# Reordering the start-up weight loads and the matmul schedule of the trunk kernel, with four-bank products in the first and output projections

A Trainium2 kernel in Tile, reviewed for correctness before it was run.

## The reference

~~~python
import jax, jax.numpy as jnp
from jax import lax
import numpy as np
D_MODEL = 2048
BATCH = 1
SEQ = 256
DEPTH = 1
DEC_BATCH = 8
DEC_SEQ = 4
PAST_LEN = 2048
PAGE_SIZE = 128
D_MIX = D_MODEL
D_CONV = D_MIX // 2
N_CONV_HEADS = 4
D_POOL = D_MIX - D_CONV
N_POOL_GROUPS = 4
POOL_GROUP_W = D_POOL // N_POOL_GROUPS
POOL_WINDOWS = (2, 4, 8, 16)
POOL_MAX = 16
CONV_W = 31
D_FF = 4 * D_MODEL
D_IN = 2 * D_CONV + D_POOL
EPS = 1e-6
kernel_name = "hymba_style_conformer_conv_multiscale_pool_decoder_step"
def rmsnorm(x, g):
    xf = x.astype(jnp.float32)
    y = xf * lax.rsqrt(jnp.mean(xf * xf, axis=-1, keepdims=True) + EPS)
    return (y * g.astype(jnp.float32)).astype(x.dtype)
def layernorm(x, g, b):
    xf = x.astype(jnp.float32)
    mu = jnp.mean(xf, axis=-1, keepdims=True)
    var = jnp.mean(jnp.square(xf - mu), axis=-1, keepdims=True)
    y = (xf - mu) * lax.rsqrt(var + EPS)
    return (y * g.astype(jnp.float32) + b.astype(jnp.float32)).astype(x.dtype)
def depthwise_causal_conv(u_ext, w, b):
    c = u_ext.shape[-1]
    y = lax.conv_general_dilated(
        u_ext, w[:, None, :].astype(u_ext.dtype), window_strides=(1,), padding="VALID",
        dimension_numbers=("NWC", "WIO", "NWC"), feature_group_count=c)
    return y + b
def multiscale_pool(z_ext, pos0):
    bsz, L, _ = z_ext.shape
    H = POOL_MAX - 1
    T = L - H
    zf = z_ext.astype(jnp.float32).reshape(bsz, L, N_POOL_GROUPS, POOL_GROUP_W)
    cs = jnp.concatenate([jnp.zeros_like(zf[:, :1]), jnp.cumsum(zf, axis=1)], axis=1)
    win = jnp.array(POOL_WINDOWS, dtype=jnp.int32)
    hi = H + 1 + jnp.arange(T, dtype=jnp.int32)
    lo = hi[:, None] - win[None, :]
    g_idx = jnp.arange(N_POOL_GROUPS)[None, :]
    s = cs[:, hi] - cs[:, lo, g_idx]
    pos = pos0 + jnp.arange(T, dtype=jnp.int32)
    cnt = jnp.minimum(win[None, :], pos[:, None] + 1).astype(jnp.float32)
    d = s / cnt[None, :, :, None] - zf[:, H:]
    return d.astype(z_ext.dtype)
def trunk_layer(x, hist_conv, hist_pool, pos0, norm1_g, w_in, b_in, conv_w, conv_b,
                ln_g, ln_b, pool_w, pool_scale, w_out, norm2_g, w_ff1, w_ff2):
    bsz, T, _ = x.shape
    h = rmsnorm(x, norm1_g)
    proj = jnp.einsum("btd,de->bte", h, w_in) + b_in
    a, gate, z = proj[..., :D_CONV], proj[..., D_CONV:2 * D_CONV], proj[..., 2 * D_CONV:]
    u = a * jax.nn.sigmoid(gate)
    u_ext = jnp.concatenate([hist_conv.astype(u.dtype), u], axis=1)
    c = jax.nn.silu(layernorm(depthwise_causal_conv(u_ext, conv_w, conv_b), ln_g, ln_b))
    z_ext = jnp.concatenate([hist_pool.astype(z.dtype), z], axis=1)
    d = multiscale_pool(z_ext, pos0)
    p = jnp.einsum("btgc,gce->btge", d, pool_w).reshape(bsz, T, D_POOL) * pool_scale
    mix = jnp.concatenate([c, p], axis=-1)
    x = x + jnp.einsum("btm,md->btd", mix, w_out)
    h2 = rmsnorm(x, norm2_g)
    f = jnp.square(jax.nn.relu(jnp.einsum("btd,df->btf", h2, w_ff1)))
    x = x + jnp.einsum("btf,fd->btd", f, w_ff2)
    return x, u_ext[:, -(CONV_W - 1):], z_ext[:, -(POOL_MAX - 1):]
def setup_inputs(seed: int = 0) -> dict:
    key = jax.random.key(seed)
    ks = jax.random.split(key, 20)
    n = jax.random.normal
    f32 = jnp.float32
    return {
        "x_prompt": n(ks[0], (BATCH, SEQ, D_MODEL), f32),
        "x_sample": n(ks[1], (DEC_BATCH, DEC_SEQ, D_MODEL), f32),
        "state_conv": 0.5 * n(ks[2], (DEPTH, DEC_BATCH, CONV_W - 1, D_CONV), f32),
        "state_pool": n(ks[3], (DEPTH, DEC_BATCH, POOL_MAX - 1, D_POOL), f32),
        "norm1_g": 1.0 + 0.02 * n(ks[4], (DEPTH, D_MODEL), f32),
        "w_in": n(ks[5], (DEPTH, D_MODEL, D_IN), f32) * D_MODEL ** -0.5,
        "b_in": 0.02 * n(ks[6], (DEPTH, D_IN), f32),
        "conv_w": n(ks[7], (DEPTH, CONV_W, D_CONV), f32) * CONV_W ** -0.5,
        "conv_b": 0.02 * n(ks[8], (DEPTH, D_CONV), f32),
        "ln_g": 1.0 + 0.02 * n(ks[9], (DEPTH, D_CONV), f32),
        "ln_b": 0.02 * n(ks[10], (DEPTH, D_CONV), f32),
        "pool_w": n(ks[11], (DEPTH, N_POOL_GROUPS, POOL_GROUP_W, POOL_GROUP_W), f32) * POOL_GROUP_W ** -0.5,
        "pool_scale": 1.0 + 0.1 * n(ks[12], (DEPTH, D_POOL), f32),
        "w_out": n(ks[13], (DEPTH, D_MIX, D_MODEL), f32) * D_MIX ** -0.5,
        "norm2_g": 1.0 + 0.02 * n(ks[14], (DEPTH, D_MODEL), f32),
        "w_ff1": n(ks[15], (DEPTH, D_MODEL, D_FF), f32) * D_MODEL ** -0.5,
        "w_ff2": n(ks[16], (DEPTH, D_FF, D_MODEL), f32) * D_FF ** -0.5,
        "norm_f": 1.0 + 0.02 * n(ks[17], (D_MODEL,), f32),
    }
def reference(x_prompt, x_sample, state_conv, state_pool, norm1_g, w_in, b_in, conv_w, conv_b,
              ln_g, ln_b, pool_w, pool_scale, w_out, norm2_g, w_ff1, w_ff2, norm_f):
    xp, xs = x_prompt, x_sample
    conv_p, pool_p, conv_s, pool_s = [], [], [], []
    zc = jnp.zeros((BATCH, CONV_W - 1, D_CONV), x_prompt.dtype)
    zp = jnp.zeros((BATCH, POOL_MAX - 1, D_POOL), x_prompt.dtype)
    for l in range(DEPTH):
        params = (norm1_g[l], w_in[l], b_in[l], conv_w[l], conv_b[l], ln_g[l], ln_b[l],
                  pool_w[l], pool_scale[l], w_out[l], norm2_g[l], w_ff1[l], w_ff2[l])
        xp, cp, pp = trunk_layer(xp, zc, zp, 0, *params)
        xs, cs_, ps_ = trunk_layer(xs, state_conv[l], state_pool[l], PAST_LEN, *params)
        conv_p.append(cp); pool_p.append(pp); conv_s.append(cs_); pool_s.append(ps_)
    y_prompt = rmsnorm(xp, norm_f)
    y_sample = rmsnorm(xs, norm_f)
    new_conv_prompt = jnp.stack(conv_p, axis=0)
    new_pool_prompt = jnp.stack(pool_p, axis=0)
    new_conv_sample = jnp.stack(conv_s, axis=0)
    new_pool_sample = jnp.stack(pool_s, axis=0)
    return (y_prompt, y_sample, new_conv_prompt, new_pool_prompt, new_conv_sample, new_pool_sample)
_drawn_inputs = setup_inputs
def setup_inputs(seed=0):
    import zlib
    import numpy as np
    out = dict(_drawn_inputs(seed))
    spreads = {}
    factors = {'conv_b': 3.792, 'ln_g': 6.448, 'ln_b': 7.948, 'norm2_g': 3.435, 'norm_f': 2.812}
    for name, (base, spread) in spreads.items():
        noise = np.random.default_rng([zlib.crc32(name.encode()), seed]).standard_normal(out[name].shape)
        drawn = base * np.exp(spread * noise) if base else spread * noise
        out[name] = __import__('jax').numpy.asarray(drawn.astype(out[name].dtype))
    for name, factor in factors.items():
        out[name] = (out[name] * factor).astype(out[name].dtype)
    return out
~~~

## The kernel before

This version passed the check below.

~~~python
import itertools
from types import SimpleNamespace
from contextlib import ExitStack, contextmanager, nullcontext
import concourse.bass as bass
import concourse.tile as tile
from concourse import mybir
from concourse._compat import with_exitstack
from concourse.masks import make_identity
F32 = mybir.dt.float32
F32R = mybir.dt.float32r
AF = mybir.ActivationFunctionType
ALU = mybir.AluOpType
AX = mybir.AxisListType
PSUM = bass.MemoryType.PSUM
P = 128
D = 2048
SEQ = 256
NB, NS = 8, 4
T = SEQ + NB * NS
TB = T // 3
DC = DP = 1024
DFF = 8192
CW = 31
CH = CW - 1
PH = 15
POOL_MAX = 16
EPS = 1e-6
KT = D // P
N8 = DC // P
WINDOWS = (2, 4, 8, 16)
FCH = 2048
US = CH + NS
UO = CH + SEQ
UL = UO + NB * US
ZS = PH + NS
ZO = PH + SEQ
ZL = ZO + NB * ZS
LATER = 1000000
GROUPS = (3, 2, 1, 0)
SEQUENCE = [(_s[0], int(_s[1])) for _s in "c0 c1 c2 c3 c4 p3 c5 p2 P3 c6 p1 P2 p0 c7 P1 P0".split()]
TURNS = ("c4", "c5", "c6", "c7")
def weight_blocks():
    yield "pool_w", 0, (0, P)
    for kind, i in SEQUENCE:
        if kind != "P":
            cols = (i * P, DC + i * P) if kind == "c" else (2 * DC + 2 * i * P, 2 * DC + (2 * i + 1) * P)
            for r in range(0, D, 1024):
                yield "w_in", r, cols
    for r in (DC, 0):
        for c in range(0, D, 256):
            yield "w_out", r, (c, c + P)
    for ch in range(0, DFF, FCH):
        for c in range(ch, ch + FCH, 256):
            for r in range(0, D, 1024):
                yield "w_ff1", r, (c, c + P)
        for c in range(0, D, 256):
            for r in range(ch, ch + FCH, 1024):
                yield "w_ff2", r, (c, c + P)
TURN = "110100" * 4 + "01" * 6 + "1100" * 3
WAYS = {"c2": "GVGV", "c3": "GDGG", "c4": "GDGD", "p3": "GDDG", "c5": "GDGD", "c": "GGGV", "p": "GVVG", "w": "GG", "ff": "VV"}
VEC = (("norm1_g", 16), ("b_in", 24), ("conv_b", 8), ("ln_g", 8), ("ln_b", 8), ("pool_scale", 8), ("norm2_g", 16), ("norm_f", 16))
OFF, NV = {}, 0
for _k, _n in VEC:
    OFF[_k] = NV
    NV += _n
NG = VEC[0][1]
CWO = NV
NV += N8 * CW
@with_exitstack
def trunk_kernel(ctx: ExitStack, tc: tile.TileContext, io):
    nc = tc.nc
    const = ctx.enter_context(tc.tile_pool(name="const", bufs=1))
    rowp = ctx.enter_context(tc.tile_pool(name="rowp", bufs=2))
    wraw = ctx.enter_context(tc.tile_pool(name="wraw", bufs=6))
    wspl = ctx.enter_context(tc.tile_pool(name="wspl", bufs=5))
    actp = ctx.enter_context(tc.tile_pool(name="actp", bufs=8))
    tmpp = ctx.enter_context(tc.tile_pool(name="tmpp", bufs=8))
    prdp = ctx.enter_context(tc.tile_pool(name="prdp", bufs=2))
    acc = ctx.enter_context(tc.tile_pool(name="acc", bufs=2, space=PSUM))
    cvp = ctx.enter_context(tc.tile_pool(name="cvp", bufs=2, space=PSUM))
    msp = ctx.enter_context(tc.tile_pool(name="msp", bufs=1, space=PSUM))
    seen = {}
    def nm(s):
        seen[s] = seen.get(s, 0) + 1
        return f"{s}{seen[s]}"
    @contextmanager
    def later(by=LATER):
        tc.cur_priority += by
        yield
        tc.cur_priority -= by
    def row(name):
        return rowp.tile([P, T], F32, name=nm(name), tag="row")
    def rows(t):
        return t[:, 1:3, :], t[:, 0:4:3, :]
    def act2(name, **kw):
        return rows(actp.tile([P, 4, T], F32R, name=nm(name), **(kw or {"tag": "act"})))
    def tmp(name, n=T, tag="tmp", bufs=2):
        return tmpp.tile([P, n], F32, name=nm(name), tag=tag, bufs=bufs)
    def ms(name):
        return msp.tile([P, 2, 512], F32, name=nm(name), tag="ms")
    def f32(t):
        return t.bitcast(F32)
    def both(r):
        return r[:, None, :T].to_broadcast([P, 2, T])
    def samples(ap, n):
        return ap.rearrange("p (b t) -> p b t", t=n)
    vec = const.tile([P, NV], F32, name="vec")
    xT = const.tile([P, KT, T], F32, name="xT")
    u_all = const.tile([P, N8, UL], F32, name="u_all")
    zp = ctx.enter_context(tc.tile_pool(name="zp", bufs=1))
    z_all = zp.tile([P, N8, ZL], F32, name="z_all", tag="z")
    def v(key, j):
        return vec[:, OFF[key] + j : OFF[key] + j + 1]
    def raw_tile():
        return wraw.tile([P, 4, 256], F32, name=nm("wr"), tag="wr")
    blocks = iter(range(5, io["w"].shape[0]))
    def load():
        src, raw = io["w"][next(blocks)], []
        for h in range(2):
            raw.append((raw_tile(), src[:, 4 * h : 4 * h + 4, :]))
            nc.sync.dma_start(*raw[-1])
        return raw
    def load_pool(g):
        raw, src = raw_tile(), io["w"][0]
        nc.sync.dma_start(raw[:, 0:2, :], src[:, 2 * g : 2 * g + 2, :])
        return raw
    raws = []
    def by_pair(t):
        return t[:].rearrange("p (i k) c -> p i k c", i=2)
    def first_weights(k, n, queue):
        if k % 2 == 0:
            raws.append(by_pair(raw_tile()))
        src = io["w"][1 + k // 8 : 4 + k // 8 : 2].rearrange("b p k c -> p b k c")
        queue.dma_start(raws[-1][:, :, k % 2 : k % 2 + n, :], src[:, :, k % 8 : k % 8 + n, :])
    def first_x(k, n):
        nc.sync.dma_start(xT[:, k : k + n, :], io["xT"][:, k : k + n, :])
    FIRST = [(0, 1), (1, 1)] + [(k, 2) for k in range(2, KT, 2)]
    for k in range(2):
        first_weights(k, 1, nc.scalar)
    nc.sync.dma_start(vec[:, 0:NG], io["vec"][:, 0:NG])
    for k, n in FIRST[:6]:
        first_x(k, n)
        if k > 1:
            first_weights(k, n, nc.sync)
    ones = const.tile([P, P], F32, name="ones")
    nc.vector.memset(ones, 1.0 / DC)
    few = const.tile([P, 1], F32, name="few")
    def load_table(func, src):
        nc.scalar.activation(few[: src.shape[0], :], src, func)
    load_table(AF.Sqrt, ones[:, 0:1])
    warm = ms("warm")
    for j in range(9):
        nc.tensor.matmul(warm[:, 0, 0:P], ones, ones, start=True, stop=True)
    ident = const.tile([TB, TB], F32, name="ident", padded_shape=[TB, TB + 40])
    make_identity(nc, ident)
    rcnt = const.tile([P, 2 * POOL_MAX - 3], F32, name="rcnt")
    for w in WINDOWS:
        for t in range(w - 1):
            nc.gpsimd.memset(rcnt[:, w - 2 + t : w - 1 + t], w / (t + 1))
    nc.gpsimd.memset(u_all[:, :, 0:CH], 0.0)
    means = const.tile([P, P], F32R, name="means")
    nc.vector.tensor_scalar(means, ones, DC / D, None, op0=ALU.mult)
    cst = const.tile([P, 32], F32, name="cst")
    eps, mean_d = cst[:, 0:1], cst[:, 1:2]
    nc.vector.memset(eps, EPS)
    nc.vector.memset(mean_d, 1.0 / D)
    def inverse_root(mean, root, y, out):
        nc.vector.reciprocal(y, root)
        nc.vector.scalar_tensor_tensor(out=root, in0=mean, scalar=EPS, in1=y, op0=ALU.add, op1=ALU.mult)
        nc.vector.scalar_tensor_tensor(out=root, in0=root, scalar=-0.5, in1=y, op0=ALU.mult, op1=ALU.mult)
        nc.vector.scalar_tensor_tensor(out=out, in0=root, scalar=1.5, in1=y, op0=ALU.add, op1=ALU.mult)
    def rsqrt_sums(parts, scale, after=None):
        pq = ms("pt")
        pt = pq[:, 0, :]
        for n, t in enumerate(parts):
            for j in range(3):
                last = mm(pt[:TB, j : j + 1], t[:, j * TB : (j + 1) * TB], ones[:, 0:1], start=n + j == 0, stop=n == len(parts) - 1 and j == 2)
        st = const.tile([TB, 12], F32, name=nm("st"))
        s = [st[:, 3 * j : 3 * j + 3] for j in range(4)]
        nc.vector.tensor_scalar(s[0], pt[:TB, 0:3], scale * DC, EPS, op0=ALU.mult, op1=ALU.add)
        nc.scalar.activation(s[1], s[0], AF.Sqrt)
        if after is not None:
            load_table(after, s[1][:, 0:1])
        nc.vector.reciprocal(s[2], s[1])
        nc.vector.tensor_tensor(s[3], s[2], s[2], op=ALU.mult)
        nc.vector.scalar_tensor_tensor(out=s[3], in0=s[3], scalar=-0.5, in1=s[0], op0=ALU.mult, op1=ALU.mult)
        nc.vector.scalar_tensor_tensor(out=s[2], in0=s[3], scalar=1.5, in1=s[2], op0=ALU.add, op1=ALU.mult)
        return s[2], pq[:, 1, :T], last
    def spread(sums):
        s, pr, _ = sums
        for j in range(3):
            last = mm(pr[:, j * TB : (j + 1) * TB], s[:, j : j + 1].to_broadcast([TB, P]), ident, start=j == 0, stop=j == 2)
        return pr, last
    turns = {}
    def split_part(raw, src, hi, lo, way):
        nc.scalar.copy(hi, raw)
        if way == "D":
            nc.scalar.activation(lo, f32(hi), AF.Copy, scale=-1.0)
            nc.gpsimd.dma_start(lo, src, accum_op=ALU.add)
        elif way == "V":
            nc.vector.tensor_tensor(lo, raw, f32(hi), op=ALU.subtract)
        else:
            for j in range(0, raw.shape[1], 2):
                nc.gpsimd.tensor_tensor(lo[:, j : j + 2, :], raw[:, j : j + 2, :], f32(hi[:, j : j + 2, :]), op=ALU.subtract)
    def spl():
        return [wspl.tile([P, 4, 256], F32R, name=nm("w" + part), tag="w" + part) for part in ("hi", "lo")]
    def columns(hi, lo, k, m):
        return hi[:, k, m * P : (m + 1) * P], lo[:, k, m * P : (m + 1) * P]
    def split(halves, stage="ff"):
        parts = []
        for raw, src in halves:
            turns[stage] = turns.get(stage, -1) + 1
            parts.append(spl())
            ways = WAYS.get(stage) or WAYS[stage[0]]
            split_part(raw, src, *parts[-1], ways[turns[stage] % len(ways)])
        return lambda k, m: columns(*parts[k // 4], k % 4, m)
    chain = []
    def mm(*args, **kw):
        with tc.issue_after(chain[-1]) if chain else nullcontext():
            last = nc.tensor.matmul(*args, **kw)
        if chain:
            chain[0] = last.ins
        return last
    def gemm(banks, rhs, m_outer=False, between={}, classes=""):
        n = len(rhs)
        gets = ready.pop(0)
        units = [(k, 2) for k in range(0, n, 2)]
        if len(banks) == 4:
            units[:1] = [(0, 1), (1, 1)]
        pairs = [(k, width, m) for k, width in units for m in range(len(banks))]
        if m_outer:
            pairs.sort(key=lambda p: p[2])
        parts = {1: ((0, 0, 0), (0, 0, 1), (0, 1, 0)), 2: ((0, 0, 0), (1, 0, 0), (0, 1, 0), (1, 1, 0), (1, 0, 1), (0, 0, 1))}
        todo, begins = [], {}
        for k, width, m in pairs:
            if m == 0:
                begins[len(todo)] = k
            todo += [(k + d, m, w, x) for d, w, x in parts[width]]
        head = todo[: len(classes)]
        for j, c in enumerate(classes):
            todo[j] = next(p for p in head if (p[0] + p[3]) % 2 == int(c))
            head.remove(todo[j])
        ends = {m: [f(j for j, p in enumerate(todo) if p[1] == m) for f in (min, max)] for m in range(len(banks))}
        for j, (k, m, w, x) in enumerate(todo):
            if begins.get(j) in between:
                between[begins[j]]()
            last = mm(banks[m][:, :T], gets[k // 8](k % 8, m)[w], rhs[k][x], start=j == ends[m][0], stop=j == ends[m][1])
        ready.extend(itertools.islice(weights, 1))
        return last.ins
    def bank2():
        return acc.tile([P, 2, 512], F32, name=nm("ac"), tag="ac")
    def each(bk):
        return [bk[:, m, :] for m in range(2)]
    def halves(x2):
        return [(x2[0][:, m, :], x2[1][:, m, :]) for m in range(2)]
    hx, firsts = [], []
    def first_split(k0, n):
        for k in range(k0, k0 + n):
            if k % 2 == 0:
                hx.extend(halves(act2("hx")))
            hh, hl = hx[k]
            if k == 0:
                nc.vector.tensor_scalar(hh, xT[:, k, :], v("norm1_g", k), None, op0=ALU.mult)
            else:
                nc.scalar.activation(hh, xT[:, k, :], AF.Copy, scale=v("norm1_g", k))
            nc.vector.scalar_tensor_tensor(out=hl, in0=xT[:, k, :], scalar=v("norm1_g", k), in1=f32(hh), op0=ALU.mult, op1=ALU.subtract)
        if k0 % 2 == 0:
            firsts.append([by_pair(t) for t in spl()])
        at = slice(k0 % 2, k0 % 2 + n)
        raw, hi, lo = (t[:, :, at, :] for t in (raws[k0 // 2], *firsts[k0 // 2]))
        split_part(raw, None, hi, lo, "V")
    for j, (k, n) in enumerate(FIRST):
        if j >= 6:
            first_x(k, n)
            first_weights(k, n, nc.sync)
        first_split(k, n)
    nc.sync.dma_start(vec[:, NG:NV], io["vec"][:, NG:NV])
    korder = [2 * g + m for g in GROUPS for m in range(2)]
    def pool_weights(g):
        raw, (hi, lo) = load_pool(g), spl()
        split_part(raw[:, 0:2, :], None, hi[:, 0:2, :], lo[:, 0:2, :], "V")
        return lambda k, m: columns(hi, lo, k, m)
    def weight_groups():
        yield [lambda k, m, h=h: [t[:, m // 2, k % 2, m % 2 * P : (m % 2 + 1) * P] for t in firsts[4 * h + k // 2]] for h in range(2)]
        for kind, i in SEQUENCE[2:]:
            yield [pool_weights(i)] if kind == "P" else [split(load(), f"{kind}{i}") for _ in range(2)]
        for j in range(8):
            get = split(load(), f"w{j}")
            yield [lambda k, m, get=get: get(korder[k], m)]
        for _ in range(8):
            yield [split(load())]
        for _ in range(2 * DFF // 256):
            yield [split(load()) for _ in range(2)]
    weights = weight_groups()
    ready = [next(weights)]
    scratch = z_all[:].rearrange("p k t -> p (k t)")[:, 0 : 5 * 2 * T].rearrange("p (n k t) -> p n k t", n=5, t=T)
    tot = [scratch[:, 0], scratch[:, 1]]
    def squares():
        nc.scalar.copy(scratch[:, :, :, 0:1], f32(firsts[2][0])[:, 1, 1, 0:10].rearrange("p (n k t) -> p n k t", n=5, t=1))
        for q in range(8):
            xq = xT[:, 2 * q : 2 * q + 2, :]
            a = q // 4
            dst = scratch[:, 2 + q % 3] if q % 4 else tot[a]
            nc.scalar.activation(dst, xq, AF.Square)
            if q % 4:
                nc.vector.tensor_tensor(tot[a], tot[a], dst, op=ALU.add)
        nc.vector.tensor_tensor(tot[0], tot[0], tot[1], op=ALU.add)
        nc.vector.tensor_tensor(tot[0][:, 0, :], tot[0][:, 0, :], tot[0][:, 1, :], op=ALU.add)
        return [tot[0][:, 0, :]]
    rb = row("rb")
    cs, pcs = [], []
    sum_c = tmpp.tile([P, 2, T], F32, name="sum_c", tag="ag2", bufs=2)
    def history(i):
        nc.sync.dma_start(u_all[:, i, UO:UL], io["hist_c"][:, i, :])
    def conv_products(i, **kw):
        history(i)
        banks = each(bank2())
        gemm(banks, hx, **kw)
        return banks
    def conv_pair(i, banks):
        up = u_all[:, i, 0:UO]
        us = samples(u_all[:, i, UO:UL], US)
        ta, gate = [b[:, :T] for b in banks]
        for b in (gate, ta):
            nc.vector.tensor_tensor(b, b, rb, op=ALU.mult)
        tg = tmpp.tile([P, 2, T], F32, name=nm("tg"), tag="ag", bufs=2)[:, 0, :]
        nc.scalar.activation(tg, gate, AF.Sigmoid, bias=v("b_in", 8 + i))
        if i == N8 - 1:
            load_table(AF.Sqrt, tg[:, 0:1])
        for out, a, b in ((up[:, CH:UO], ta[:, :SEQ], tg[:, :SEQ]), (us[:, :, CH:US], samples(ta[:, SEQ:T], NS), samples(tg[:, SEQ:T], NS))):
            nc.vector.scalar_tensor_tensor(out=out, in0=a, scalar=v("b_in", i), in1=b, op0=ALU.add, op1=ALU.mult)
        if i % 2 == 0:
            cs.append(actp.tile([P, 2, T], F32, name=nm("c"), tag="c", bufs=4))
        c = cs[i // 2][:, i % 2, :]
        with later():
            if i % 2 == 0:
                pcs.append(cvp.tile([P, 2, SEQ], F32, name=nm("pc"), tag="cv"))
            pc = pcs[i // 2][:, i % 2, :]
            cwv = vec[:, CWO + i * CW : CWO + (i + 1) * CW]
            nc.scalar.activation(pc, up[:, 0:SEQ], AF.Identity, bias=v("conv_b", i), scale=cwv[:, 0:1])
            for w in range(1, CW):
                dst = pc if w < CW - 1 else c[:, 0:SEQ]
                nc.vector.scalar_tensor_tensor(out=dst, in0=up[:, w : w + SEQ], scalar=cwv[:, w : w + 1], in1=pc, op0=ALU.mult, op1=ALU.add)
            prd = prdp.tile([P, NB, NS, CW + 1], F32, name=nm("prd"), tag="prd")
            nc.scalar.activation(prd[:, :, :, CW], ones[:, 0 : NB * NS].rearrange("p (b t) -> p b t", t=NS), AF.Identity, bias=v("conv_b", i), scale=0.0)
            for t in range(NS):
                nc.gpsimd.tensor_tensor(prd[:, :, t, 0:CW], us[:, :, t : t + CW], cwv[:, None, :].to_broadcast([P, NB, CW]), op=ALU.mult)
            cso = c[:, SEQ:T]
            nc.vector.tensor_reduce(samples(cso, NS), prd, axis=AX.X, op=ALU.add)
            if i % 2 and 1 < i < N8 - 1:
                for m in range(2):
                    nc.gpsimd.tensor_tensor(sum_c[:, m, :], (cs[0] if i == 3 else sum_c)[:, m, :], cs[i // 2][:, m, :], op=ALU.add)
            if i == N8 - 2:
                for part in (sum_c[:, 1, :], c):
                    nc.gpsimd.tensor_tensor(sum_c[:, 0, :], sum_c[:, 0, :], part, op=ALU.add)
    dd = {}
    def pool_group(g):
        nc.sync.dma_start(z_all[:, 2 * g : 2 * g + 2, ZO:ZL], io["hist_p"][:, 2 * g : 2 * g + 2, :])
        bk = bank2()
        gemm(each(bk), hx)
        z = z_all[:, 2 * g : 2 * g + 2, :]
        tz = tmpp.tile([P, 2, T], F32, name=nm("tz"), tag="ag", bufs=2)
        nc.vector.tensor_tensor(tz, bk[:, :, :T], both(rb), op=ALU.mult)
        for m in range(2):
            b_in = v("b_in", 16 + 2 * g + m)
            nc.scalar.activation(z[:, m, PH:ZO], tz[:, m, 0:SEQ], AF.Identity, bias=b_in)
            nc.scalar.activation(samples(z[:, m, ZO:ZL], ZS)[:, :, PH:ZS], samples(tz[:, m, SEQ:T], NS), AF.Identity, bias=b_in)
        s, w = z, 1
        while w < WINDOWS[g]:
            s2 = tmpp.tile([P, 2, ZL], F32, name=nm("s"), tag="s", bufs=2)
            for m in range(2):
                nc.gpsimd.tensor_tensor(s2[:, m, 2 * w - 1 :], s[:, m, 2 * w - 1 :], s[:, m, w - 1 : ZL - w], op=ALU.add)
            s, w = s2, 2 * w
        d = tmpp.tile([P, 2, T], F32, name=nm("d"), tag="ag2", bufs=2)
        first_sums = s[:, :, PH : PH + w - 1]
        nc.gpsimd.tensor_tensor(first_sums, first_sums, rcnt[:, None, w - 2 : 2 * w - 3].to_broadcast([P, 2, w - 1]), op=ALU.mult)
        nc.vector.scalar_tensor_tensor(out=d[:, :, 0:SEQ], in0=s[:, :, PH:ZO], scalar=1.0 / w, in1=z[:, :, PH:ZO], op0=ALU.mult, op1=ALU.subtract)
        news = [x[:, :, ZO:ZL].rearrange("p m (b t) -> p m b t", t=ZS)[:, :, :, PH:] for x in (s, z)]
        for m in range(2):
            nc.gpsimd.tensor_scalar(news[0][:, m], news[0][:, m], 1.0 / w, None, op0=ALU.mult)
            nc.gpsimd.tensor_tensor(samples(d[:, m, SEQ:T], NS), news[0][:, m], news[1][:, m], op=ALU.subtract)
        dh, dl = act2("dx", tag="p", bufs=4)
        nc.scalar.copy(dh, d)
        nc.vector.tensor_tensor(dl, d, f32(dh), op=ALU.subtract)
        dd[g] = dh, dl
    mixp = {}
    def pool_products(g):
        bk = ms("pp")
        gemm(each(bk), halves(dd[g]))
        last = SimpleNamespace(ins=chain[0])
        for m, (mh, ml) in enumerate(halves(dd[g])):
            i = 2 * g + m
            nc.scalar.activation(mh, bk[:, m, :T], AF.Copy, scale=v("pool_scale", i))
            nc.vector.scalar_tensor_tensor(out=ml, in0=bk[:, m, :T], scalar=v("pool_scale", i), in1=f32(mh), op0=ALU.mult, op1=ALU.subtract)
            mixp[i] = (mh, ml)
        return last
    for i in range(2):
        history(i)
    diag = []
    pair0 = each(bank2())
    pair1 = [cvp.tile([P, 512], F32, name=nm("ac"), tag="cv") for m in range(2)]
    def first_sums():
        diag.append(rsqrt_sums(squares(), 1.0 / D, AF.Sigmoid))
        return diag[0][2]
    def first_rows():
        pr, last = spread(diag[0])
        nc.scalar.copy(rb, pr)
        return last
    chain.append(gemm(pair0 + pair1, hx, classes="010" * 4 + "101" * 4 + "01" * 24 + TURN))
    third = conv_products(2, between={0: first_sums, 4: first_rows}, classes="01" * 15 + TURN)
    nc.gpsimd.memset(z_all[:, :, 0:PH], 0.0)
    conv_pair(0, pair0)
    conv_pair(1, pair1)
    conv_pair(2, third)
    def pool_between():
        ready.extend(itertools.islice(weights, 1))
        return pool_products(1)
    for kind, i in SEQUENCE[3:]:
        if kind == "c":
            conv_pair(i, conv_products(i, between={8: pool_between} if i == 7 else {}, classes=TURN if f"c{i}" in TURNS else ""))
        elif kind == "p":
            pool_group(i)
        elif i != 1:
            pool_products(i)
    with later(2 * LATER):
        nc.sync.dma_start(io["u_out"], u_all[:, :, UO - CH : UL])
        nc.sync.dma_start(io["z_out"], z_all[:, :, ZO - PH : ZL])
    norm = {}
    def ln_mean():
        norm["mean"] = ms("pmean")[:, 0, :T]
        mm(norm["mean"], ones, sum_c[:, 0, :], start=True, stop=False)
        return mm(norm["mean"], ones, cs[-1][:, 1, :], start=False, stop=True)
    def ln_sums():
        ssc = None
        for c in cs:
            nc.vector.tensor_tensor(c, c, norm["mean"][:, None, :].to_broadcast([P, 2, T]), op=ALU.subtract)
            q = tmpp.tile([P, 2, T], F32, name=nm("q2"), tag="ag" if ssc is None else "ag2", bufs=2)
            nc.scalar.activation(q, c, AF.Square)
            if ssc is None:
                ssc = q
            else:
                nc.vector.tensor_tensor(ssc, ssc, q, op=ALU.add)
        nc.vector.tensor_tensor(ssc[:, 0, :], ssc[:, 0, :], ssc[:, 1, :], op=ALU.add)
        norm["sums"] = rsqrt_sums([ssc[:, 0, :]], 1.0 / DC, AF.Silu)
        return norm["sums"][2]
    def ln_rows():
        norm["rows"], last = spread(norm["sums"])
        return last
    BETWEEN = {5: {4: ln_mean}, 6: {6: ln_sums}, 7: {2: ln_rows}}
    for g in range(8):
        bk = bank2()
        gemm(each(bk), [mixp[k] for k in korder], between=BETWEEN.get(g, {}), classes=TURN if g in (1, 4) else "")
        x2 = xT[:, 2 * g : 2 * g + 2, :]
        nc.vector.tensor_tensor(x2, x2, bk[:, :, :T], op=ALU.add)
    mixc = []
    for j, c in enumerate(cs):
        n = tmpp.tile([P, 2, T], F32, name=nm("n"), tag="ag", bufs=2)
        nc.vector.tensor_tensor(n, c, norm["rows"][:, None, :].to_broadcast([P, 2, T]), op=ALU.mult)
        for m in range(2):
            i = 2 * j + m
            nc.scalar.activation(n[:, m, :], n[:, m, :], AF.Silu, bias=v("ln_b", i), scale=v("ln_g", i))
        mh, ml = act2("mx")
        nc.scalar.copy(mh, n)
        nc.vector.tensor_tensor(ml, n, f32(mh), op=ALU.subtract)
        mixc += halves((mh, ml))
    x1 = []
    ss2 = row("ss2")
    for g in range(8):
        bk = bank2()
        gemm(each(bk), mixc, classes=TURN if g in (1, 4) else "")
        x2 = xT[:, 2 * g : 2 * g + 2, :]
        nc.vector.tensor_tensor(x2, x2, bk[:, :, :T], op=ALU.add)
        if g < 4:
            a2 = halves(act2("ax", tag="p", bufs=4))
        elif g < 6:
            if g == 4:
                ax45 = zp.tile([P, N8 * ZL], F32R, name="ax45", tag="z")
                ax45 = ax45[:, 32 : 32 + 8 * T].rearrange("p (g r t) -> p g r t", g=2, r=4)
            a2 = halves(rows(ax45[:, g - 4]))
        else:
            a2 = []
            for m in range(2):
                t2 = actp.tile([P, 2, T], F32R, name=nm("ax"), tag="c", bufs=4)
                a2.append((t2[:, 1 - m, :], t2[:, m, :]))
        for m, (ah, al) in enumerate(a2):
            k = 2 * g + m
            xk = xT[:, k, :]
            nc.scalar.activation(ah, xk, AF.Copy, scale=v("norm2_g", k))
            nc.vector.scalar_tensor_tensor(out=al, in0=xk, scalar=v("norm2_g", k), in1=f32(ah), op0=ALU.mult, op1=ALU.subtract)
            x1.append((ah, al))
            if k == 0:
                nc.scalar.activation(ss2, xk, AF.Square)
            else:
                q2 = tmp("q")
                nc.scalar.activation(q2, xk, AF.Square)
                nc.gpsimd.tensor_tensor(ss2, ss2, q2, op=ALU.add)
    rows2 = []
    def second_rows():
        hl = actp.tile([P, 4, T], F32R, name="hl", tag="act")
        hi, lo = hl[:, 1, :], hl[:, 0, :]
        nc.scalar.copy(hi, ss2)
        nc.vector.tensor_tensor(lo, ss2, f32(hi), op=ALU.subtract)
        bk, r2 = ms("mean2"), row("r2")
        mean, root = bk[:, 0, :T], bk[:, 1, :T]
        mm(mean, means, hi, start=True, stop=False)
        last = mm(mean, means, lo, start=False, stop=True)
        nc.scalar.activation(root, mean, AF.Sqrt, bias=eps)
        inverse_root(mean, root, r2, r2)
        rows2.append(r2)
        return last
    for ch in range(DFF // FCH):
        fx = []
        for g in range(FCH // 256):
            bk = bank2()
            gemm(each(bk), x1, between={4: second_rows} if ch == 0 and g == 0 else {}, classes=TURN if ch == 0 and g == 1 else "")
            if ch == 0 and g == 2:
                chain.clear()
            t = tmpp.tile([P, 2, T], F32, name=nm("t"), tag="ag", bufs=2)
            nc.vector.scalar_tensor_tensor(out=t, in0=bk[:, :, :T], scalar=0.0, in1=both(rows2[0]), op0=ALU.max, op1=ALU.mult)
            f = tmpp.tile([P, 2, T], F32, name=nm("f"), tag="ag2", bufs=2)
            nc.scalar.activation(f, t, AF.Square)
            fh, fl = act2("fx")
            nc.scalar.copy(fh, f)
            nc.vector.tensor_tensor(fl, f, f32(fh), op=ALU.subtract)
            fx += halves((fh, fl))
        last = ch == DFF // FCH - 1
        for g in range(8):
            bk = bank2()
            banks = each(bk)
            if last and g == 7:
                banks[1] = bank2()[:, 1, :]
            gemm(banks, fx, m_outer=last and g == 7)
            for m in range(2):
                k = 2 * g + m
                xk = xT[:, k, :]
                if last:
                    nc.vector.tensor_tensor(xk, xk, banks[m][:, :T], op=ALU.add)
                    if k == 0:
                        ssf = row("ssf")
                        nc.scalar.activation(ssf, xk, AF.Square)
                    else:
                        qf = tmp("q")
                        nc.scalar.activation(qf, xk, AF.Square)
                        if k < KT - 1:
                            nc.vector.tensor_tensor(ssf, ssf, qf, op=ALU.add)
                    nc.scalar.activation(xk, xk, AF.Copy, scale=v("norm_f", k))
                elif m:
                    x2 = xT[:, 2 * g : 2 * g + 2, :]
                    nc.vector.tensor_tensor(x2, x2, bk[:, :, :T], op=ALU.add)
    ends = ms("ends")
    sums_f, rows_f = ends[:TB, 0, 0:3], ends[:, 1, :T]
    idle = cvp.tile([P, 512], F32, name="idle", tag="cv")
    for n, (part, busy) in enumerate(((ssf, 3), (qf, 4))):
        for j in range(3):
            last = nc.tensor.matmul(sums_f[:, j : j + 1], part[:, j * TB : (j + 1) * TB], mean_d[:, 0:1], start=n + j == 0, stop=n == 1 and j == 2)
        with tc.issue_after(last.ins):
            for j in range(busy):
                nc.tensor.matmul(idle[:, 0:P], ones, ones, start=True, stop=True)
    root, first, s_f = [cst[:TB, 2 + 3 * j : 5 + 3 * j] for j in range(3)]
    nc.scalar.activation(root, sums_f, AF.Sqrt, bias=eps[:TB, :])
    inverse_root(sums_f, root, first, s_f)
    for j in range(3):
        nc.tensor.matmul(rows_f[:, j * TB : (j + 1) * TB], s_f[:, j : j + 1].to_broadcast([TB, P]), ident, start=j == 0, stop=j == 2)
    rf = row("rf")
    queues = (nc.sync, nc.scalar)
    def finish(eng, r, pieces):
        for j, (k0, n) in enumerate(pieces):
            xk = xT[:, k0 : k0 + n, :]
            eng.tensor_tensor(xk, xk, r[:, None, :].to_broadcast([P, n, T]), op=ALU.mult)
            queues[j % 2].dma_start(io["yT"][:, k0 : k0 + n, :], xk)
    finish(nc.vector, rows_f, ((0, 1), (1, 1), (2, 2), (4, 2), (6, 3), (9, 3)))
    nc.scalar.copy(rf, rows_f)
    finish(nc.gpsimd, rf, [(k, 1) for k in range(12, KT)])
def kernel(**inputs):
    import numpy as np
    import concourse.bacc as _bacc
    import concourse.tile as _tile
    from concourse import mybir as _mybir
    from concourse.bass_utils import run_bass_kernel_spmd as _run
    a = {k: np.asarray(x) for k, x in inputs.items()}
    def cols(x):
        return x.reshape(-1, P).T
    def history(x, room):
        h = x.shape[1]
        x = np.pad(x, ((0, 0), (0, NS), (0, 0))).reshape(NB, room, N8, P)
        return x.transpose(3, 2, 0, 1).reshape(P, N8, NB * room)
    def block(name, row, cols):
        w = a[name].reshape(-1, a[name].shape[-1])[row : row + 1024]
        w = np.concatenate([w[:, c : c + P] for c in cols], axis=1)
        return w.reshape(8, P, 256).transpose(1, 0, 2)
    conv_w = a["conv_w"][0].reshape(CW, N8, P).transpose(2, 1, 0).reshape(P, N8 * CW)
    x = np.concatenate([a["x_prompt"].reshape(SEQ, D), a["x_sample"].reshape(NB * NS, D)])
    arrays = {
        "vec": np.concatenate([cols(a[k].reshape(-1)) for k, _ in VEC] + [conv_w], axis=1),
        "xT": x.T.reshape(KT, P, T).transpose(1, 0, 2),
        "hist_c": history(a["state_conv"][0], US),
        "hist_p": history(a["state_pool"][0], ZS),
        "w": np.stack([block(*b) for b in weight_blocks()]),
    }
    arrays = {f"in_{k}": np.ascontiguousarray(x) for k, x in arrays.items()}
    outs = {"yT": (P, KT, T), "u_out": (P, N8, UL - UO + CH), "z_out": (P, N8, ZL - ZO + PH)}
    nc = _bacc.Bacc("TRN2", target_bir_lowering=False, num_devices=1)
    io = {k[3:]: nc.dram_tensor(k, x.shape, _mybir.dt.from_np(x.dtype), kind="ExternalInput").ap() for k, x in arrays.items()}
    for k, shape in outs.items():
        io[k] = nc.dram_tensor(f"out_{k}", shape, F32, kind="ExternalOutput").ap()
    with _tile.TileContext(nc, schedule_with_timeline_sim=True) as tc:
        trunk_kernel(tc, io)
    r = _run(nc, [arrays], core_ids=[0]).results[0]
    y = r["out_yT"].transpose(1, 0, 2).reshape(D, T).T
    def state(x, h):
        x = x.transpose(2, 1, 0).reshape(-1, N8 * P)
        return x[None, None, :h], x[h:].reshape(1, NB, h + NS, N8 * P)[:, :, NS:]
    cp, cs = state(r["out_u_out"], CH)
    pp, ps = state(r["out_z_out"], PH)
    return tuple(np.ascontiguousarray(o) for o in (y[:SEQ].reshape(1, SEQ, D), y[SEQ:].reshape(NB, NS, D), cp, pp, cs, ps))
~~~

## The change

The change retimes the kernel around its tensor-engine stream. The second start-up weight slice is issued from the scalar queue after the first activation-table load. The first product walks k one tile at a time over four banks, and the RMS sums move into its tail. The conv half of the output projection opens with a four-bank product over two weight blocks. The first feed-forward group is held undrained until the second group has computed the row scale, and the final row spread is written to a second PSUM bank for the scalar copy.

~~~diff
--- before.py
+++ after.py
@@ -1,6 +1,5 @@
 import itertools
-from types import SimpleNamespace
 from contextlib import ExitStack, contextmanager, nullcontext
 import concourse.bass as bass
 import concourse.tile as tile
 from concourse import mybir
@@ -37,9 +36,9 @@
 ZL = ZO + NB * ZS
 LATER = 1000000
 GROUPS = (3, 2, 1, 0)
 SEQUENCE = [(_s[0], int(_s[1])) for _s in "c0 c1 c2 c3 c4 p3 c5 p2 P3 c6 p1 P2 p0 c7 P1 P0".split()]
-TURNS = ("c4", "c5", "c6", "c7")
+TURNS = ("c5", "c7")
 def weight_blocks():
     yield "pool_w", 0, (0, P)
     for kind, i in SEQUENCE:
         if kind != "P":
@@ -134,10 +133,9 @@
         queue.dma_start(raws[-1][:, :, k % 2 : k % 2 + n, :], src[:, :, k % 8 : k % 8 + n, :])
     def first_x(k, n):
         nc.sync.dma_start(xT[:, k : k + n, :], io["xT"][:, k : k + n, :])
     FIRST = [(0, 1), (1, 1)] + [(k, 2) for k in range(2, KT, 2)]
-    for k in range(2):
-        first_weights(k, 1, nc.scalar)
+    first_weights(0, 1, nc.scalar)
     nc.sync.dma_start(vec[:, 0:NG], io["vec"][:, 0:NG])
     for k, n in FIRST[:6]:
         first_x(k, n)
         if k > 1:
@@ -147,8 +145,9 @@
     few = const.tile([P, 1], F32, name="few")
     def load_table(func, src):
         nc.scalar.activation(few[: src.shape[0], :], src, func)
     load_table(AF.Sqrt, ones[:, 0:1])
+    first_weights(1, 1, nc.scalar)
     warm = ms("warm")
     for j in range(9):
         nc.tensor.matmul(warm[:, 0, 0:P], ones, ones, start=True, stop=True)
     ident = const.tile([TB, TB], F32, name="ident", padded_shape=[TB, TB + 40])
@@ -220,14 +219,14 @@
             last = nc.tensor.matmul(*args, **kw)
         if chain:
             chain[0] = last.ins
         return last
-    def gemm(banks, rhs, m_outer=False, between={}, classes=""):
+    def gemm(banks, rhs, m_outer=False, between={}, classes="", singly=False):
         n = len(rhs)
         gets = ready.pop(0)
         units = [(k, 2) for k in range(0, n, 2)]
-        if len(banks) == 4:
-            units[:1] = [(0, 1), (1, 1)]
+        if singly:
+            units = [(k, 1) for k in range(n)]
         pairs = [(k, width, m) for k, width in units for m in range(len(banks))]
         if m_outer:
             pairs.sort(key=lambda p: p[2])
         parts = {1: ((0, 0, 0), (0, 0, 1), (0, 1, 0)), 2: ((0, 0, 0), (1, 0, 0), (0, 1, 0), (1, 1, 0), (1, 0, 1), (0, 0, 1))}
@@ -286,9 +285,11 @@
             yield [pool_weights(i)] if kind == "P" else [split(load(), f"{kind}{i}") for _ in range(2)]
         for j in range(8):
             get = split(load(), f"w{j}")
             yield [lambda k, m, get=get: get(korder[k], m)]
-        for _ in range(8):
+        a, b = split(load()), split(load())
+        yield [lambda k, m: (a, b)[m // 2](k, m % 2)]
+        for _ in range(6):
             yield [split(load())]
         for _ in range(2 * DFF // 256):
             yield [split(load()) for _ in range(2)]
     weights = weight_groups()
@@ -386,15 +387,13 @@
     mixp = {}
     def pool_products(g):
         bk = ms("pp")
         gemm(each(bk), halves(dd[g]))
-        last = SimpleNamespace(ins=chain[0])
         for m, (mh, ml) in enumerate(halves(dd[g])):
             i = 2 * g + m
             nc.scalar.activation(mh, bk[:, m, :T], AF.Copy, scale=v("pool_scale", i))
             nc.vector.scalar_tensor_tensor(out=ml, in0=bk[:, m, :T], scalar=v("pool_scale", i), in1=f32(mh), op0=ALU.mult, op1=ALU.subtract)
             mixp[i] = (mh, ml)
-        return last
     for i in range(2):
         history(i)
     diag = []
     pair0 = each(bank2())
@@ -405,23 +404,20 @@
     def first_rows():
         pr, last = spread(diag[0])
         nc.scalar.copy(rb, pr)
         return last
-    chain.append(gemm(pair0 + pair1, hx, classes="010" * 4 + "101" * 4 + "01" * 24 + TURN))
-    third = conv_products(2, between={0: first_sums, 4: first_rows}, classes="01" * 15 + TURN)
+    chain.append(gemm(pair0 + pair1, hx, between={15: first_sums}, singly=True))
+    third = conv_products(2, between={2: first_rows}, classes="01" * 18 + TURN)
     nc.gpsimd.memset(z_all[:, :, 0:PH], 0.0)
     conv_pair(0, pair0)
     conv_pair(1, pair1)
     conv_pair(2, third)
-    def pool_between():
-        ready.extend(itertools.islice(weights, 1))
-        return pool_products(1)
     for kind, i in SEQUENCE[3:]:
         if kind == "c":
-            conv_pair(i, conv_products(i, between={8: pool_between} if i == 7 else {}, classes=TURN if f"c{i}" in TURNS else ""))
+            conv_pair(i, conv_products(i, classes=TURN if f"c{i}" in TURNS else ""))
         elif kind == "p":
             pool_group(i)
-        elif i != 1:
+        else:
             pool_products(i)
     with later(2 * LATER):
         nc.sync.dma_start(io["u_out"], u_all[:, :, UO - CH : UL])
         nc.sync.dma_start(io["z_out"], z_all[:, :, ZO - PH : ZL])
@@ -445,12 +441,12 @@
         return norm["sums"][2]
     def ln_rows():
         norm["rows"], last = spread(norm["sums"])
         return last
-    BETWEEN = {5: {4: ln_mean}, 6: {6: ln_sums}, 7: {2: ln_rows}}
+    BETWEEN = {5: {2: ln_mean}, 6: {6: ln_sums}, 7: {2: ln_rows}}
     for g in range(8):
         bk = bank2()
-        gemm(each(bk), [mixp[k] for k in korder], between=BETWEEN.get(g, {}), classes=TURN if g in (1, 4) else "")
+        gemm(each(bk), [mixp[k] for k in korder], between=BETWEEN.get(g, {}), classes=TURN if g == 1 else "")
         x2 = xT[:, 2 * g : 2 * g + 2, :]
         nc.vector.tensor_tensor(x2, x2, bk[:, :, :T], op=ALU.add)
     mixc = []
     for j, c in enumerate(cs):
@@ -466,9 +462,15 @@
     x1 = []
     ss2 = row("ss2")
     for g in range(8):
         bk = bank2()
-        gemm(each(bk), mixc, classes=TURN if g in (1, 4) else "")
+        if g % 2 == 0:
+            bks = [bank2(), bank2()] if g == 0 else [bank2()]
+        bk = bks[g] if g < 2 else bks[0] if g % 2 == 0 else bank2()
+        if g == 0:
+            gemm(each(bks[0]) + each(bks[1]), mixc, classes="01" * 24 + TURN)
+        elif g > 1:
+            gemm(each(bk), mixc)
         x2 = xT[:, 2 * g : 2 * g + 2, :]
         nc.vector.tensor_tensor(x2, x2, bk[:, :, :T], op=ALU.add)
         if g < 4:
             a2 = halves(act2("ax", tag="p", bufs=4))
@@ -508,22 +510,26 @@
         inverse_root(mean, root, r2, r2)
         rows2.append(r2)
         return last
     for ch in range(DFF // FCH):
-        fx = []
+        fx, done = [], []
         for g in range(FCH // 256):
             bk = bank2()
-            gemm(each(bk), x1, between={4: second_rows} if ch == 0 and g == 0 else {}, classes=TURN if ch == 0 and g == 1 else "")
+            gemm(each(bk), x1, between={2: second_rows} if ch == 0 and g == 1 else {}, classes="01" * 6 + TURN if ch == 0 and g == 1 else "")
             if ch == 0 and g == 2:
                 chain.clear()
-            t = tmpp.tile([P, 2, T], F32, name=nm("t"), tag="ag", bufs=2)
-            nc.vector.scalar_tensor_tensor(out=t, in0=bk[:, :, :T], scalar=0.0, in1=both(rows2[0]), op0=ALU.max, op1=ALU.mult)
-            f = tmpp.tile([P, 2, T], F32, name=nm("f"), tag="ag2", bufs=2)
-            nc.scalar.activation(f, t, AF.Square)
-            fh, fl = act2("fx")
-            nc.scalar.copy(fh, f)
-            nc.vector.tensor_tensor(fl, f, f32(fh), op=ALU.subtract)
-            fx += halves((fh, fl))
+            done.append(bk)
+            if ch or g:
+                for bk in done:
+                    t = tmpp.tile([P, 2, T], F32, name=nm("t"), tag="ag", bufs=2)
+                    nc.vector.scalar_tensor_tensor(out=t, in0=bk[:, :, :T], scalar=0.0, in1=both(rows2[0]), op0=ALU.max, op1=ALU.mult)
+                    f = tmpp.tile([P, 2, T], F32, name=nm("f"), tag="ag2", bufs=2)
+                    nc.scalar.activation(f, t, AF.Square)
+                    fh, fl = act2("fx")
+                    nc.scalar.copy(fh, f)
+                    nc.vector.tensor_tensor(fl, f, f32(fh), op=ALU.subtract)
+                    fx += halves((fh, fl))
+                done = []
         last = ch == DFF // FCH - 1
         for g in range(8):
             bk = bank2()
             banks = each(bk)
@@ -546,9 +552,9 @@
                     nc.scalar.activation(xk, xk, AF.Copy, scale=v("norm_f", k))
                 elif m:
                     x2 = xT[:, 2 * g : 2 * g + 2, :]
                     nc.vector.tensor_tensor(x2, x2, bk[:, :, :T], op=ALU.add)
-    ends = ms("ends")
+    ends, again = ms("ends"), cvp.tile([P, 512], F32, name="again", tag="cv")[:, :T]
     sums_f, rows_f = ends[:TB, 0, 0:3], ends[:, 1, :T]
     idle = cvp.tile([P, 512], F32, name="idle", tag="cv")
     for n, (part, busy) in enumerate(((ssf, 3), (qf, 4))):
         for j in range(3):
@@ -558,19 +564,20 @@
                 nc.tensor.matmul(idle[:, 0:P], ones, ones, start=True, stop=True)
     root, first, s_f = [cst[:TB, 2 + 3 * j : 5 + 3 * j] for j in range(3)]
     nc.scalar.activation(root, sums_f, AF.Sqrt, bias=eps[:TB, :])
     inverse_root(sums_f, root, first, s_f)
-    for j in range(3):
-        nc.tensor.matmul(rows_f[:, j * TB : (j + 1) * TB], s_f[:, j : j + 1].to_broadcast([TB, P]), ident, start=j == 0, stop=j == 2)
+    for spread_f in (rows_f, again):
+        for j in range(3):
+            nc.tensor.matmul(spread_f[:, j * TB : (j + 1) * TB], s_f[:, j : j + 1].to_broadcast([TB, P]), ident, start=j == 0, stop=j == 2)
     rf = row("rf")
     queues = (nc.sync, nc.scalar)
     def finish(eng, r, pieces):
         for j, (k0, n) in enumerate(pieces):
             xk = xT[:, k0 : k0 + n, :]
             eng.tensor_tensor(xk, xk, r[:, None, :].to_broadcast([P, n, T]), op=ALU.mult)
             queues[j % 2].dma_start(io["yT"][:, k0 : k0 + n, :], xk)
     finish(nc.vector, rows_f, ((0, 1), (1, 1), (2, 2), (4, 2), (6, 3), (9, 3)))
-    nc.scalar.copy(rf, rows_f)
+    nc.scalar.copy(rf, again)
     finish(nc.gpsimd, rf, [(k, 1) for k in range(12, KT)])
 def kernel(**inputs):
     import numpy as np
     import concourse.bacc as _bacc
~~~

## The check

The check is the build for the chip, then a run in the instruction-level simulator with its race detector on. The run must end, and the outputs must be finite and agree with the reference within bounds. The ways it can end:

A. it passes
B. a data race: two accesses to the same memory (SBUF, PSUM or DRAM) that nothing orders, a PSUM bank conflict among them
C. a semaphore race: a wait that different increments can meet, or an increment or clear that is not ordered with a wait and can change what the wait sees
D. deadlock or hang: instructions wait on each other for ever, whether the build finds the cycle, the simulator stops, or the run times out
E. NaN or inf turns up in an output or on the way
F. wrong values: finite, but they differ from the reference by more than the check allows
G. a read of memory that was never written or still holds another tile's data, or an access out of bounds
H. the build refuses the kernel: no space, an operand or instruction that the hardware rules do not allow, or a check of the builder such as low-precision accumulation
I. the chip stops the program with an error

## The review, before the run

**Start-up weight loads: least trusted.** `first_weights` picks its destination from list state. It runs `raws.append(by_pair(raw_tile()))` only when `k % 2 == 0`, then writes `raws[-1][:, :, k % 2 : k % 2 + n, :]`.

Previously k=0 and k=1 were called back to back, so both landed in `raws[0]`. Now `first_weights(0, 1, nc.scalar)` comes first. The loop over `FIRST[:6]` then calls it for k = 2, 4, 6 and 8, and each call appends a tile. Only after `load_table(AF.Sqrt, ones[:, 0:1])` does `first_weights(1, 1, nc.scalar)` run.

At that point `len(raws)` is 5 and `raws[-1]` is the tile of k=8/9. Two things follow.
- The weights of k=1 go into `raws[4][:, :, 1:2, :]`, over those of k=9. Tile orders the two DMAs, so this is wrong data and not a race.
- `raws[0][:, :, 1:2, :]` has no writer. `first_split(1, 1)` takes `raws[k0 // 2]` = `raws[0]` with `at = slice(1, 2)`. `split_part` then runs `nc.scalar.copy(hi, raw)` and a vector subtract on it.

`raws[0]` is the first tile of the `wr` tag, so no earlier tile filled those bytes. They are never-written SBUF, which the simulator holds as NaN. If execution continued, the NaN would enter the k=1 hi/lo weights and all four banks of c0 and c1. No other line writes that half: the other early loads append their own tiles.

**Build-time risks, which would come first.**
- Class strings: `next(...)` needs matching counts. TURN has 48 characters, 24 of each class. c2 uses 36+48=84, 42 of each. The four-bank projection uses 48+48=96, exactly 4 units × 4 banks × 6. FF1 g=1 uses 12+48=60, 30 of each. All balance.
- Weight groups: removing `pool_between` restores one pop per sequence entry. The conv half of `w_out` has 1+6 groups for gemms at g=0 and g=2..7. FF has 64 groups for 64 gemms. `(a, b)[m // 2](k, m % 2)` selects columns correctly, and a and b are never rebound.
- Split slots: the a/b group needs four of the five `whi`/`wlo` slots, as the w_in groups already do.
- PSUM: `acc` takes 4 banks, `cv` 2 and `ms` 2, 8 in all. The leftover `bk = bank2()` in the projection loop is never written, so it takes no slot. `bks[0]` and `bks[1]` fill both `acc` slots and are drained at g=0 and g=1.
- FF1: the undrained g=0 and g=1 tiles fill both `acc` slots. Of PSUM, `second_rows` needs only `ms`, and it reads `ss2`, so it can finish and let both drain before g=2. No cycle.

**Ordering without the chain.** `first_sums` now runs inside the first gemm, before `chain.append`, so its three column matmuls are not chained. They share one bank of one tile, and Tile keeps two TensorE instructions there in queue order, so the `start` on column 0 still comes first. `first_rows` has its data dependency on `s`.

**Between hooks.** The keys 15 (`singly`), 2 and 6 all occur in `begins`, so every hook fires. `rows2[0]` is appended during g=1, before its first use.

**The end.** `again` and `idle` take the two `cv` slots. Scalar reads `again` while vector reads `rows_f`, in different banks. `again` receives the same three matmuls over all T columns. Safe.

**Numerics elsewhere.** Reordering the accumulations only changes fp32 rounding.

The uninitialised read is certain. The doubt is whether the tool reports the read itself or the NaN it carries.

A 3%, B 2%, C 1%, D 3%, E 36%, F 4%, G 48%, H 2%, I 1%.

Forecast: G.

## The result

The version read memory that it had not written, or went out of bounds.

~~~text
RuntimeError: Attempt to read data for sbuf tensor wr1_92 (id: 10) accessed memory that's uninitialized
~~~

## The repair

A later version passed the same check. Against the failing version:

~~~diff
--- before.py
+++ after.py
@@ -130,7 +130,7 @@
         if k % 2 == 0:
             raws.append(by_pair(raw_tile()))
         src = io["w"][1 + k // 8 : 4 + k // 8 : 2].rearrange("b p k c -> p b k c")
-        queue.dma_start(raws[-1][:, :, k % 2 : k % 2 + n, :], src[:, :, k % 8 : k % 8 + n, :])
+        queue.dma_start(raws[k // 2][:, :, k % 2 : k % 2 + n, :], src[:, :, k % 8 : k % 8 + n, :])
     def first_x(k, n):
         nc.sync.dma_start(xT[:, k : k + n, :], io["xT"][:, k : k + n, :])
     FIRST = [(0, 1), (1, 1)] + [(k, 2) for k in range(2, KT, 2)]
@@ -462,13 +462,11 @@
     x1 = []
     ss2 = row("ss2")
     for g in range(8):
-        bk = bank2()
-        if g % 2 == 0:
-            bks = [bank2(), bank2()] if g == 0 else [bank2()]
-        bk = bks[g] if g < 2 else bks[0] if g % 2 == 0 else bank2()
         if g == 0:
-            gemm(each(bks[0]) + each(bks[1]), mixc, classes="01" * 24 + TURN)
-        elif g > 1:
+            joint = [bank2(), bank2()]
+            gemm(each(joint[0]) + each(joint[1]), mixc, classes="01" * 24 + TURN)
+        bk = joint[g] if g < 2 else bank2()
+        if g > 1:
             gemm(each(bk), mixc)
         x2 = xT[:, 2 * g : 2 * g + 2, :]
         nc.vector.tensor_tensor(x2, x2, bk[:, :, :T], op=ALU.add)
~~~

## Which parts matter

Each of these was run through the same check:

- only the part of the repair at lines 133 to 133 (from `queue.dma_start(raws[-1][:, :, k % 2 : k % 2 + n, :], src[:, :, k % 8 `) of the failing version: passed the check
- only the part of the repair at lines 465 to 471 (from `bk = bank2()`) of the failing version: read memory that it had not written, or went out of bounds, as before

## Why

**The fault.** `first_weights` took its destination from the length of a list. It appends a tile only for even k (`if k % 2 == 0: raws.append(by_pair(raw_tile()))`) and then writes `raws[-1][:, :, k % 2 : k % 2 + n, :]`. That is correct for an odd k only if no other even k is called between it and its even partner. The change split the pair: `first_weights(0, 1, nc.scalar)` stays at the front, and `first_weights(1, 1, nc.scalar)` moves behind `load_table(AF.Sqrt, ones[:, 0:1])`. The loop over `FIRST[:6]` now lies between them.

**The count.**
- The call for k=0 appends `raws[0]`.
- `FIRST[:6]` is (0,1), (1,1), (2,2), (4,2), (6,2), (8,2). The test `if k > 1` lets four calls through, for k = 2, 4, 6 and 8, and these append `raws[1]` to `raws[4]`.
- The call for k=1 appends nothing, so `raws[-1]` is `raws[4]`. It writes slice `1:2` there, which is the place of k=9.
- Slice `1:2` of `raws[0]` has no writer.

**The message.** `first_split(1, 1)` takes `raws[k0 // 2]`, which is `raws[0]`, with `at = slice(1, 2)`, and passes that slice to `split_part` with way `"V"`. The first instruction there is `nc.scalar.copy(hi, raw)`. The vector subtract after it also reads `raw`, but it needs `hi` and so comes after the copy.

The tool names `wr1_92`. `raw_tile` names its tiles with `nm("wr")`, and its first call is the one for k=0, so `wr1` is the tile behind `raws[0]`. The name agrees with the count; the message gives no slice. The message does not name the reading instruction. That it is the scalar copy follows from the code.

**A second error on the same line.** The misplaced DMA also replaces the k=9 weights of c0 and c1 with those of k=1. The run stopped at the read, so this was never seen as wrong values (not run on its own).

**The repair.** The line that matters is `queue.dma_start(raws[k // 2][:, :, k % 2 : k % 2 + n, :], ...)`. It computes the destination from k, by the same rule that `first_split` uses to read. For even k, `k // 2` is the index of the tile just appended, so those calls are unchanged. For k=1 it is 0. The missing half of `raws[0]` gets its weights and k=9 keeps its own. This is a cure, not a silencing: the right bytes arrive and the late issue point on the scalar queue stays. Run alone, it passed.

**What has nothing to do with it.** The second part rewrites the bank selection in the loop over `mixc`. It drops a `bk = bank2()` whose tile is never written, and it simplifies `bks` into `joint`. Run alone, it failed as before. Since the first part passed without it, the leftover tile did no harm in this check. It is tidying.

**Not settled.** No run shows what the outputs would have been had the read been let through.

## On a chip

Yes, by the code: c0 and c1 would use whatever bytes lay in the unwritten half of `raws[0]` as the k=1 weights, and the k=1 weights in place of k=9's, so the products would be wrong without an error being needed. Nothing shown says what those SBUF bytes would hold, and no chip run is shown.

## The review in hindsight

The review named the cause and the right letter. The deciding step was to count the list at the moved call: "At that point `len(raws)` is 5 and `raws[-1]` is the tile of k=8/9." It then asked who else writes the k=1 half of `raws[0]`, found nobody, and followed `first_split(1, 1)` to the reader.

It also saw the overwritten k=9 weights, which the message does not mention and the repair line puts right as well.

Its remaining doubt was between the read and the NaN that the read would carry. The tool stopped at the read. Its judgement that the unwritten `bk = bank2()` takes no slot fits the run in which the one-line repair passed with that line still there.

## What to carry to other kernels

When a call is moved, look for state that its helper takes from call order, such as `raws[-1]`, a counter or an iterator, and count that state at the new place. Compare the rule by which the writer picks a buffer with the rule by which the reader picks it. Here one went by list length and the other by `k0 // 2`, and computing both from k was enough to pass. A misplaced write can have two victims: the slice left unwritten and the slice written over.
